# A change to a kernel

A Trainium2 kernel in Tile. Each change is traced through the code before it is run; then its result is given, and at the end why.

## The inputs

From the reference program:

~~~python
D_MODEL = 1024
BATCH = 1
SEQ = 512
DEPTH = 1
CHUNK = 64
Q_BLOCK = 128
PLE_DIM = 256
D_FF = 4 * D_MODEL
EPS = 1e-6
GLA_HEADS = 4
GLA_DK = D_MODEL // 16
GLA_DV = D_MODEL // 8
GLA_GATE_RANK = 16
GLA_TAU = 16.0
GLA_WIDTH = GLA_HEADS * GLA_DV
MLA_HEADS = 8
MLA_NOPE = 64
MLA_ROPE = 32
MLA_V = 64
MLA_QK = MLA_NOPE + MLA_ROPE
MLA_Q_RANK = 256
MLA_KV_RANK = 128
MLA_WIDTH = MLA_HEADS * MLA_V
ROPE_THETA = 10000.0
D_MIX = GLA_WIDTH + MLA_WIDTH
IN_SPLITS = (GLA_HEADS * GLA_DK, GLA_HEADS * GLA_DK, GLA_WIDTH, GLA_GATE_RANK,
             GLA_WIDTH, MLA_Q_RANK, MLA_KV_RANK, MLA_ROPE)
D_IN = (GLA_HEADS * GLA_DK * 2 + GLA_WIDTH * 2 + GLA_GATE_RANK
        + MLA_Q_RANK + MLA_KV_RANK + MLA_ROPE)
DEPTH_2 = 2
N_MIXERS = 2
POOL_WINDOWS = (2, 4, 8, 16)
POOL_GROUPS = len(POOL_WINDOWS)
POOL_GW = D_MODEL // POOL_GROUPS
N_HEADS = 16
HEAD_DIM = D_MODEL // N_HEADS
LEFT_CHUNKS = 8
BAND_CHUNKS = LEFT_CHUNKS + 1
BAND = BAND_CHUNKS * CHUNK
REL_CLIP = 256
def setup_inputs(seed=0):
    out = dict(first_inputs(seed))
    for name, value in second_inputs(seed + 1).items():
        if name != "x":
            out[name + "_2"] = value
    return out
def setup_inputs(seed=0):
    import zlib
    import numpy as np
    out = dict(_drawn_inputs(seed))
    spreads = {}
    factors = {'gla_gate_b': 2.862,
     'mla_q_norm': 5.756,
     'mla_kv_norm': 3.155,
     'qk_norm_q': 5.426,
     'qk_norm_k': 5.377,
     'ple_norm': 4.417,
     'b_ple_gate': 4.48,
     'mix_norm_2': 5.76,
     'ffn_norm_2': 4.712,
     'pool_b_2': 4.63,
     'attn_q_norm_2': 8.0,
     'attn_k_norm_2': 8.0,
     'attn_rel_bias_2': 8.0,
     'ffn_conv_b_2': 6.759}
    for name, (base, spread) in spreads.items():
        noise = np.random.default_rng([zlib.crc32(name.encode()), seed]).standard_normal(out[name].shape)
        drawn = base * np.exp(spread * noise) if base else spread * noise
        out[name] = __import__('jax').numpy.asarray(drawn.astype(out[name].dtype))
    for name, factor in factors.items():
        out[name] = (out[name] * factor).astype(out[name].dtype)
    return out
~~~

## The kernel

This version passes the check below. Parts that the changes do not touch are left out, as marked.

~~~python
from contextlib import ExitStack
import numpy as np
import concourse.bass as bass
import concourse.tile as tile
from concourse import mybir
from concourse._compat import with_exitstack
F32 = mybir.dt.float32
F32R = mybir.dt.float32r
I32 = mybir.dt.int32
AF = mybir.ActivationFunctionType
OP = mybir.AluOpType
AX = mybir.AxisListType
P = 128
T = 512
NT = T // P
# ... lines 16 to 21 left out
LEVELS = (64, 32, 16, 8, 4, 2, 1)
# ... lines 23 to 25 left out
RC1 = 6.28125
RC2 = 0.00193500518798828125
RC3 = TWO_PI - RC1 - RC2
MAGIC = 12582912.0
def groups(n, most):
    k = -(-n // most)
    size = [n // k + (i < n % k) for i in range(k)]
    at, out = 0, []
    for s in size:
        out.append(list(range(at, at + s)))
        at += s
    return out
QG1 = [1] * (FF1 // P // 4)
QG2 = [1] + [2] * (FF2 // P // 4 - 1) + [1] * 2
PHASES = (("b11", 0, True, "a11"), ("b21", 1, True, "a12"), ("n3", 2, True, "sum"), ("n2", 0, False, "sum"),
          ("n1", 0, False, "low"), ("b22", 0, False, "sum"), ("t4", 3, True, "a22"))
ORDER = (2, 0, 1, 3, 6, 4, 5)
LOADS = (("sum", 0, -3, (2,)), ("a11", 0, 1, ()), ("a12", 1, 2, ()), ("low", 2, 2.5, (3,)), ("a22", 3, 4, ()))
ADDED = {2: 3, 3: 1}
GIVEN = {0: "a11", 1: "a12", 4: "low", 5: "sum", 6: "a22"}
COLS = {}
ncol = 0
for _name, _n in (
    ("attn_norm", 8), ("mlp_norm", 8), ("ple_norm", 8), ("b_ple", 8), ("mix0", 8), ("mix1", 8), ("ffn0", 8),
    ("ffn1", 8), ("pool_b", 8), ("pool_s", 8), ("q_norm", 2), ("kv_norm", 1), ("mla_gq", 1), ("mla_gk", 1),
    ("att_gq", 1), ("att_gk", 1), ("cw0", 66), ("cw1", 66), ("cb0", 22), ("cb1", 22),
):
    COLS[_name] = ncol
    ncol += _n
class Pace:
    def __init__(self):
        self.free = dict.fromkeys(("tensor", "vector", "scalar", "gpsimd", "sync"), 0.0)
        self.ready, self.open, self.banks, self.table = {}, {}, [0.0] * 8, None
        self.mine, self.again, self.step = set(), set(), 0
    def allot(self, tile):
        self.ready[tile.tensor.name] = self.banks.pop(0)
        self.open[tile.tensor.name] = (0, 0.0)
    def give_up(self, n):
        for name in sorted(self.open, key=lambda k: self.open[k][0])[-n:]:
            self.banks.append(self.open.pop(name)[1])
    @staticmethod
    def size(x):
        return int(np.prod(x.shape[1:]))
    def note(self, engine, op, args, kw):
        aps = [x for x in list(args) + list(kw.values()) if hasattr(x, "tensor") and hasattr(x, "free_size")]
        outs = aps[:1] + ([kw["accum_out"]] if kw.get("accum_out") is not None else [])
        ins = aps[1:] + (aps[:1] if op == "copy_predicated" else [])
        n, m = self.size(outs[0]), max([self.size(x) for x in ins], default=0)
        if engine == "tensor":
            if op == "transpose":
                cost = 0.109
# ... lines 77 to 83 stand in the diff
            if any(n > 1 and x.free_size() == 1 for x in ins):
                cost += 0.063
        elif engine == "scalar":
            cost = 0.09 + n / 1190 + (0.093 if len(outs) > 1 or hasattr(kw.get("scale"), "tensor") else 0)
        elif op == "dma_start":
            cost = 1.0 if engine == "gpsimd" else outs[0].shape[0] * n * 4 / 360e3
        elif engine == "gpsimd":
            cost = 0.23 + 0.165 * n if kw.get("op") == OP.pow else 0.1 + n / (350 if ins else 1400)
        if engine == "scalar":
            f = next((str(x) for x in args if isinstance(x, mybir.ActivationFunctionType)), "")
            if any(f.endswith(x) for x in ("Exp", "Ln", "Sin", "Silu", "Sigmoid")) and f != self.table:
                self.table = f
                cost += 1.28
        needs = ins + [x for x in outs if x.tensor.name not in self.mine or engine != "tensor"]
        start = max([self.free[engine]] + [self.ready.get(x.tensor.name, 0.0) for x in needs])
        if engine == "tensor":
            self.mine.add(outs[0].tensor.name)
            if outs[0].tensor.name in self.again:
                start = max(start, self.open.get(outs[0].tensor.name, (0, 0.0))[1])
        self.free[engine] = start + cost
        self.step += 1
        if engine != "tensor":
            for x in ins:
                if x.tensor.name in self.open:
                    self.open[x.tensor.name] = (self.step, start + cost + 0.08)
        for x in outs:
            self.ready[x.tensor.name] = start + cost + (2.0 if engine == "sync" else 7.0 if op == "dma_start" else 0.08)
class Engine:
    def __init__(self, pace, name, real):
        self.pace, self.name, self.real = pace, name, real
    def __getattr__(self, op):
        call = getattr(self.real, op)
        def issue(*args, **kw):
            self.pace.note(self.name, op, args, kw)
            return call(*args, **kw)
        return issue
class Engines:
    def __init__(self, pace, nc):
        for name in pace.free:
            setattr(self, name, Engine(pace, name, getattr(nc, name)))
class Norm:
    def __init__(self, gain):
        self.gain, self.xs, self.acc, self.count = gain, [None] * KD, None, 0
        self.only, self.keep = gain in ("mlp_norm", "ffn0", "ffn1"), gain in ("ffn0", "ffn1")
        self.ms = self.r = self.R = None
        self.low, self.blocks = [None] * 4, {p[0]: [None] * 4 for p in PHASES}
        self.plain = False
    def has(self, k):
        return lambda: self.xs[k] is not None
    def has_r(self):
        return self.r is not None
    def has_row(self):
        return self.R is not None
class Quad:
    def __init__(self, src):
        self.src, self.tile, self.first, self.own, self.plain = src, {}, False, False, False
class Block:
    NS, N3, NSM = 59, 8, 48
    NW, NL = 4, 7
    AHEAD_M, AHEAD_A = (1, 1), (4, 2)
    SLACK = -0.1
# ... lines 145 to 151 stand in the diff
        self.pace = Pace()
        self.tc, self.nc, self.a = tc, Engines(self.pace, tc.nc), a
        self.sp = ctx.enter_context(tc.tile_pool(name="sp", bufs=1))
        self.pp = ctx.enter_context(tc.tile_pool(name="pp", bufs=1, space=bass.MemoryType.PSUM))
        ctx.enter_context(tc.manual_schedule())
        self.tasks, self.issued = [], 0
        self.units, self.loaded, self.ready_units = [], {}, {}
        self.n_load = self.n_split = self.n_use = self.n_free = 0
        self.banks = 0
        self.done, self.lazy, self.help, self.most = set(), self.LAZY[0], self.HELP[0], 3
    def spawn(self, gen, prio):
        self.issued += 1
        self.tasks.append([(prio, self.issued), gen, None])
        self.step(self.tasks[-1])
    def step(self, task):
        try:
            task[2] = next(task[1])
        except StopIteration:
            self.tasks = [u for u in self.tasks if u is not task]
    def drive(self):
        ready = self.pace.ready
        while self.tasks:
            for t in sorted(self.tasks, key=lambda t: t[0]):
                while callable(t[2]) and t[2]() and t in self.tasks:
                    self.step(t)
            able = [(max([ready.get(x.tensor.name, 0.0) for x in t[2]], default=0.0), t) for t in self.tasks
                    if not callable(t[2])]
            if not able:
                if any(callable(t[2]) and t[2]() for t in self.tasks):
                    continue
                assert not self.tasks, "tasks wait for each other"
                return
            now = self.pace.free["tensor"] + self.SLACK
            best = min([(t[0], t) for at, t in able if at <= now], default=None, key=lambda e: e[0])
            self.step(best[1] if best else min(able, key=lambda e: (e[0], e[1][0]))[1])
    def has(self, what):
        return lambda: what in self.done
    def room(self, most=None):
        most = self.ROOM if most is None else most
        return lambda: self.banks <= most
    def slot(self, name, dt=F32, shape=(P, T)):
        return self.sp.tile(list(shape), dt, tag="s2", bufs=self.NS, name=name)
    def slot3(self, name, dt=F32, shape=(P, 768)):
        return self.sp.tile(list(shape), dt, tag="s3", bufs=self.N3, name=name)
    def small(self, name, n, dt=F32):
        return self.sp.tile([P, 16], dt, tag="sm", bufs=self.NSM, name=name)[:, :n]
    def bank(self, name):
        self.banks += 1
        assert self.banks <= 8
        t = self.pp.tile([P, T], F32, tag="ps", bufs=8, name=name)
# ... lines 202 to 206 left out
    def col(self, name, i=0, rows=slice(0, P)):
        c = COLS[name] + i
        return self.cols[rows, c:c + 1]
    def plan_loads(self):
        self.loads, known = [], set()
        for n, u in enumerate(self.units):
            if not isinstance(u[0], str):
                self.loads.append((n, n, u[0], u[1], None, ()))
            elif u[1] not in known:
                known.add(u[1])
                for name, block, at, more in LOADS:
                    at = -5 if u[1].first and name == "sum" else at
                    self.loads.append((n + at, u[1], u[1].src[block], 1024, name, more))
# ... lines 220 to 238 left out
    def split_unit(self):
# ... lines 240 to 251 left out
        for cs in (slice(0, cols // 2), slice(cols // 2, cols)):
            nc.scalar.activation(h[:, cs], t[:, cs], AF.Copy)
            self.sub(l[:, cs], t[:, cs], h[:, cs].bitcast(F32))
# ... lines 255 to 273 left out
    def unit(self, *shape):
# ... lines 275 to 278 left out
        assert cols == shape[0] * shape[1], (cols, shape)
        self.got = tuple(t[:, :cols].rearrange("p (k n) -> p k n", k=shape[0]) for t in self.ready_units.pop(n))
# ... lines 281 to 284 left out
    def first(self, aps, **cost):
        p = self.pace
        n, at = p.size(aps[0]), max(p.ready.get(x.tensor.name, 0.0) for x in aps)
        done = {e: max(p.free[e], at) + c[0] + n * c[1] + c[2] for e, c in cost.items()}
# ... lines 289 to 292 left out
    def mul(self, out, a, b):
        e = self.first((out, a, b), vector=(0.07, 1 / 960, 0), gpsimd=(0.1, 1 / 430, self.help))
        getattr(self.nc, e).tensor_mul(out, a, b)
    def scaled(self, out, src, col):
        if self.first((out, src, col), vector=(0.13, 1 / 1920, 0), scalar=(0.18, 1 / 1190, self.TURN)) == "vector":
            self.nc.vector.tensor_scalar(out, src, col, None, op0=OP.mult)
        else:
            self.nc.scalar.activation(out, src, AF.Copy, scale=col)
    def copy(self, out, ps):
        if self.first((out, ps), vector=(0.07, 1 / 960, self.TURN), scalar=(0.09, 1 / 1190, 0)) == "vector":
            self.nc.vector.tensor_copy(out, ps)
        else:
            self.nc.scalar.activation(out, ps, AF.Copy)
    def mm3(self, out, a, b, start, stop):
        mm = self.nc.tensor.matmul
        mm(out, a[0], b[0], start=start, stop=False, skip_group_check=True)
        mm(out, a[0], b[1], start=False, stop=False, skip_group_check=True)
        mm(out, a[1], b[0], start=False, stop=stop, skip_group_check=True)
    def hilo(self, name, src, scale=None, rows=P, cols=T):
# ... lines 312 to 314 left out
        if scale is None:
            nc.scalar.activation(hh, src, AF.Copy)
            nc.vector.tensor_sub(ll, src, hh.bitcast(F32))
        else:
            nc.scalar.activation(hh, src, AF.Copy, scale=scale)
# ... lines 320 to 325 left out
    def fm(self, ps, unit, acts, at=0, n=None):
        n = n or unit[0].shape[1]
        for k in range(n):
            yield lambda: acts[k] is not None
            yield [*unit, *acts[k]]
            self.mm3(ps, (unit[0][:, at + k], unit[1][:, at + k]), acts[k], k == 0, k == n - 1)
# ... lines 332 to 345 left out
    def prep(self, norm, d, x, row=True):
# ... lines 347 to 349 left out
    def prep_blocks(self, norm, d, x, row=True):
        k, col = d % 4, self.col(norm.gain, d)
        L, R = slice(0, T // 2), slice(T // 2, T)
# ... lines 353 to 357 left out
    def blocks_low(self, norm, k, x, col, h, l):
        L, R = slice(0, T // 2), slice(T // 2, T)
# ... lines 360 to 371 left out
        self.nc.scalar.activation(h, n, AF.Copy, scale=col)
        self.nc.vector.scalar_tensor_tensor(l, n, col, h.bitcast(F32), op0=OP.mult, op1=OP.subtract)
        norm.blocks["n1"][k] = h, l
    def blocks_high(self, norm, k, x, col, h, l):
        nc = self.nc
        L, R = slice(0, T // 2), slice(T // 2, T)
# ... lines 378 to 383 left out
        nc.scalar.activation(n, x, AF.Copy, scale=col)
# ... lines 385 to 395 left out
        nc.scalar.activation(t[:, L], n[:, L], AF.Copy)
        nc.vector.tensor_sub(t[:, R], n[:, L], t[:, L].bitcast(F32))
        norm.blocks["t4"][k] = t[:, L], t[:, R]
    def square(self, norm, x, row=True, late=True):
# ... lines 400 to 409 left out
    def stats(self, norm, row):
# ... lines 411 to 415 left out
        ps = self.bank("pst")
        for j in range(NT):
            nc.tensor.matmul(ps[:, j:j + 1], norm.acc[:, j * P:(j + 1) * P], self.ones[:, :1], start=True, stop=True,
                             skip_group_check=True)
# ... lines 420 to 428 left out
        for j in range(NT):
            if late:
                nc.scalar.activation(dg[:, j * P:(j + 1) * P], self.ident, AF.Copy, scale=norm.r[:, j:j + 1])
# ... lines 432 to 436 left out
        ps = self.bank("psr")
        nc.tensor.matmul(ps, self.ones, dg, start=True, stop=True)
        R = self.slot("R")
        nc.scalar.activation(R, ps, AF.Copy)
        self.free()
        norm.R = R
    def add_to(self, m, ps, after):
        yield lambda: self.x[m] is not None
        yield [ps, self.x[m]]
        if after == self.store and m == KD - 1:
            for cs in (slice(0, T // 2), slice(T // 2, T)):
                self.nc.vector.tensor_add(self.x[m][:, cs], self.x[m][:, cs], ps[:, cs])
                self.nc.sync.dma_start(self.a["out"][m][:, cs], self.x[m][:, cs])
# ... lines 450 to 456 left out
    def units_mix(self):
        a = self.a
        u = [(a["w_ckv"][0], 1024), (a["w_cq"][0], 1024), (a["w_cq"][1], 1024), (a["w_misc"][0], 512)]
        for ft in range(2):
            u += [(a["w_gqk"][i], 1024) for i in (ft, 2 + ft)]
            u += [(a[w][i], 1024) for w in ("w_gv", "w_gr") for i in (2 * ft, 2 * ft + 1)]
        out = [(a["w_out"][i], 1024) for i in range(8)]
        return u + out
    def mix_start(self, norm):
# ... lines 466 to 473 left out
        ps = self.bank("warm")
# ... lines 475 to 515 left out
        def later():
# ... lines 517 to 521 left out
            nc.vector.tensor_mul(self.gkc[:96], self.col("mla_gq", rows=slice(0, 96)),
                                 self.col("mla_gk", rows=slice(0, 96)))
            yield from self.rope_tables(pi, inv)
        return later()
    def rope_tables(self, pi, inv):
# ... lines 527 to 545 left out
        for i, key in enumerate("qk"):
            t = self.slot("rope" + key)
            for m, src in enumerate((c, s)):
                dst = t[:, m * 128:(m + 1) * 128].rearrange("p (j h i) -> p j h i", j=NT, h=2)
                g = self.rows[:, 128 + 32 * i:160 + 32 * i].rearrange("p (h i) -> p h i", h=2)
                sv = src.rearrange("p (j i) -> p j i", j=NT)
                for h in range(2):
                    v.tensor_mul(dst[:, :, h, :], sv, g[:, None, h, :].to_broadcast([P, NT, 16]))
            self.rope[key] = (t[:, :128].rearrange("p (j n) -> p j n", j=NT), t[:, 128:256].rearrange("p (j n) -> p j n", j=NT))
        self.done.add("rope")
    def latent(self, i, ps, norm):
# ... lines 557 to 562 left out
        else:
            t = self.slot("misc")
            s.activation(t[:48], ps[:48], AF.Copy)
# ... lines 566 to 572 left out
    def lat_stats(self, norm):
        nc, v = self.nc, self.nc.vector
        ps = self.bank("pls")
        for g, tiles in enumerate((self.lat[:1], self.lat[1:])):
            for j in range(NT):
                for i, t in enumerate(tiles):
                    nc.tensor.matmul(ps[:, g * NT + j:g * NT + j + 1], t[2][:, j * P:(j + 1) * P], self.ones[:, :1],
                                     start=i == 0, stop=i == len(tiles) - 1, skip_group_check=True)
# ... lines 581 to 598 left out
    def rotate(self, out, src, tab, j, n):
        v = self.nc.vector
        C, S = (t[:, j] if j is not None else t for t in tab)
# ... lines 602 to 604 left out
        if j is not None:
            C = C[:, None, :].to_broadcast([P, n, 32])
            S = S[:, None, :].to_broadcast([P, n, 32])
# ... lines 608 to 611 left out
    def mla(self, norm):
# ... lines 613 to 615 left out
        yield [t[2] for t in self.lat]
# ... lines 617 to 619 left out
        ps = self.bank("pkr")
# ... lines 621 to 626 left out
        v.tensor_mul(ks, ps[:, :128].rearrange("p (j i) -> p j i", j=NT), norm.r[:, :, None].to_broadcast([P, NT, 32]))
# ... lines 628 to 634 left out
        vm, km = [None] * NT, [self.slot3("km", shape=(P, 8, 96)) for j in range(NT)]
        qm = [self.slot3("qm", shape=(P, 8, 96)) for j in range(NT)]
        qscale = [self.small("qs", 8) for j in range(NT)]
        parts = [0]
        def keys(j, pk, pv):
# ... lines 640 to 643 left out
            s.activation(vm[j], pv, AF.Copy, scale=self.f[:, j:j + 1])
# ... lines 645 to 654 left out
            v.tensor_mul(km[j][:, :, :64], pk.rearrange("p (h i) -> p h i", h=8), ck[:, :, None].to_broadcast([P, 8, 64]))
            self.free()
            v.tensor_mul(km[j][:, :, 64:], krot[:, j, None, :].to_broadcast([P, 8, 32]),
                         rk[:, :, None].to_broadcast([P, 8, 32]))
            parts[0] += 1
        def queries(g, j, ps):
            hs = slice(4 * g, 4 * g + 4)
            yield [ps]
            s.activation(qm[j][:, hs], ps[:, :384].rearrange("p (h i) -> p h i", h=4), AF.Copy)
# ... lines 664 to 693 left out
        def heads():
            for pr in range(4):
# ... lines 696 to 698 left out
                for h in (2 * pr, 2 * pr + 1):
                    for src, sc in ((qm, None), (km, self.gkc[:96])):
# ... lines 701 to 706 left out
                        if sc is None:
                            s.activation(t, ps[:96], AF.Copy)
                        else:
                            s.activation(t, ps[:96], AF.Copy, scale=sc)
# ... lines 711 to 718 left out
    def attend(self, pr, vals, scale, bias, name, ahead, scored):
# ... lines 720 to 724 left out
        def tile_of_queries(t):
            n = (t + 1) * P
            yield self.room(5)
            yield [t for e in qk for pair in e for t in pair]
            pss = [self.bank(name + "sc") for h in range(2)]
            qs = slice(t * P, (t + 1) * P)
# ... lines 731 to 737 left out
            nb, sums, rs = (self.small(name + x, 2) for x in ("nb", "su", "rs"))
# ... lines 739 to 766 left out
            v.reciprocal(rs, sums)
            for h in range(2):
                self.scaled(pts[h][:, :n], pts[h][:, :n], rs[:, h:h + 1])
# ... lines 770 to 785 left out
            for u in side:
                for k in range(u + 1):
                    for h in range(2):
                        nc.tensor.matmul(ob[h * 64:(h + 1) * 64, u * P:(u + 1) * P], vals(k, h),
                                         turned[u][h][:, k * P:(k + 1) * P], start=k == 0, stop=k == u,
                                         skip_group_check=True)
                del turned[u]
            count[1] += len(side)
        def finish():
            yield lambda: count[1] == NT
            yield [ob]
            self.att[pr] = self.hilo("om", ob)
            self.free()
        for t in (3, 2, 1, 0):
            yield lambda: count[0] - count[1] < ahead and count[0] - count[2] < scored
# ... lines 801 to 804 left out
    def gla_inputs(self, norm, ft):
        v = self.nc.vector
        def finish(i, ps):
# ... lines 808 to 815 left out
            (self.gk if i else self.gq)[ft] = t
# ... lines 817 to 821 left out
            yield from self.fm(ps, unit, norm.xs)
            self.used(ps)
            self.spawn(finish(i, ps), 0)
    def gla_values(self, norm, ft):
        v, s = self.nc.vector, self.nc.scalar
        for which in range(2):
            yield self.room(self.ROOM - 1)
            pss = [self.bank("pgv") for b in range(2)]
            yield from self.tm(norm.xs, pss)
            yield norm.has_r
            dst = [self.slot("gg" if which else "vg") for b in range(2)]
            for j in range(NT):
                cs = slice((j % 2) * 256, (j % 2 + 1) * 256)
                s.activation(dst[j // 2][:, cs], pss[j // 2][:, cs], AF.Silu if which else AF.Copy, scale=norm.r[:, j:j + 1])
            self.free(2)
            if which:
                for t in dst:
                    t4 = t.rearrange("p (h i) -> p h i", h=4)
                    self.mul(t4, t4, self.rows[:, None, :128].to_broadcast([P, 4, 128]))
                self.gg[ft] = dst
            else:
                self.vg[ft] = dst
    def gla_gate(self):
        nc, v, s = self.nc, self.nc.vector, self.nc.scalar
        yield lambda: self.gl is not None
        zs = []
        for b in range(2):
            yield self.room(6)
            yield [self.gl, self.w2]
            ps = self.bank("pz")
            for c in range(2):
                j = 2 * b + c
                nc.tensor.matmul(ps[:, c * 256:(c + 1) * 256], self.gl[32:49, j * P:(j + 1) * P], self.w2[32:49],
                                 start=True, stop=True, skip_group_check=True)
            yield [ps]
            na, z = self.slot("na"), self.slot("lz")
            s.activation(na, ps, AF.Abs)
            v.tensor_scalar(z, ps, 0.0, None, op0=OP.min)
            self.free()
            zs.append((na, z))
        self.gl = None
        for na, z in zs:
            s.activation(na, na, AF.Exp, scale=-1.0)
        for na, z in zs:
            s.activation(na, na, AF.Ln, bias=self.ones[:, :1])
        la = []
        for na, z in zs:
            yield [na, z]
            v.tensor_sub(z, z, na)
            yield [z]
            h, l = self.slot("lah", F32R), self.slot("lal", F32R)
# ... lines 873 to 886 stand in the diff
        yield [qk]
        pd = self.bank("pd")
        for j in range(NT):
            nc.tensor.matmul(pd[:, 2 * j:2 * j + 2], qk[:, j * P:(j + 1) * P], self.halves, start=True, stop=True,
                             skip_group_check=True)
        diag = self.small("diag", 8)
        v.tensor_copy(diag, pd[:, :8])
        self.free()
        del qk
        dec, sct, out = {}, {}, []
# ... lines 897 to 903 stand in the diff
                    yield self.room(7)
                    yield [h, l, self.gla_m[i]]
                    ps = self.bank("pe")
                    nc.tensor.matmul(ps[:, :n], h, self.gla_m[i][:, :n], start=True, stop=False)
                    nc.tensor.matmul(ps[:, :n], l, self.gla_m[i][:, :n], start=False, stop=True)
                    e = self.slot("dec")
                    s.activation(e[:, :n], ps[:, :n], AF.Exp)
                    self.free()
                    es.append(e)
                q, k, kk = gq[:, js], gk[:, js], []
# ... lines 914 to 930 stand in the diff
                self.mul(c[:, P:2 * P], es[2][:, P:2 * P], k)
                v.tensor_copy(c[:, 2 * P:2 * P + 1], es[2][:, P - 1:P])
                dec[j] = kk, c
        def scores():
            for j in range(NT):
                yield lambda: j in dec and len(sct) < self.SCT
                sc = self.slot("sct")
                self.mul(sc[:, :2 * P].rearrange("p (h t) -> p h t", h=2), self.ident[:, None, :].to_broadcast([P, 2, P]),
                         diag[:, 2 * j:2 * j + 2, None].to_broadcast([P, 2, P]))
# ... lines 940 to 951 stand in the diff
                        v.copy_predicated(
                            sc[:, :2 * P].rearrange("p (c n a b) -> p c n a b", c=2, a=2, b=hb)[:, :, :, 1, :],
                            mk[:, None].to_broadcast([P, 2, 64 // hb, hb]),
                            ps[:, at:at + P].rearrange("p (c n b) -> p c n b", c=2, b=hb))
                    self.free()
                sct[j] = sc
                self.scored += 1
        def finish(b, ou):
            yield lambda: self.gg[ft] is not None
            yield [ou]
            sq = self.slot("osq")
            s.activation(sq, ou, AF.Square)
            yield [sq]
            ss = self.small("oss", 4)
            v.tensor_reduce(ss, sq.rearrange("p (h i) -> p h i", h=4), axis=AX.X, op=OP.add)
            v.tensor_scalar(ss, ss, 1.0 / 128, EPS, op0=OP.mult, op1=OP.add)
            ro = self.power("ro", ss, 4)
            yield [ro]
            on = self.slot("on")
            for hd in range(4):
                hs = slice(hd * P, (hd + 1) * P)
                v.scalar_tensor_tensor(on[:, hs], ou[:, hs], ro[:, hd:hd + 1], self.gg[ft][b][:, hs], op0=OP.mult, op1=OP.mult)
            yield self.room(7)
            yield [on]
            og = self.og[2 * ft:2 * ft + 2]
            ps = self.bank("pot")
            for h in range(2):
                for c in range(2):
                    nc.tensor.transpose(ps[:, h * 256 + c * P:h * 256 + (c + 1) * P], on[:, c * 256 + h * P:c * 256 + (h + 1) * P],
                                        self.ident)
            bs = slice(b * 256, (b + 1) * 256)
            for h in range(2):
                s.activation(og[h][0][:, bs], ps[:, h * 256:(h + 1) * 256], AF.Copy)
            for h in range(2):
                v.tensor_sub(og[h][1][:, bs], ps[:, h * 256:(h + 1) * 256], og[h][0][:, bs].bitcast(F32))
            self.free()
            out.append(b)
            if len(out) == 2:
                self.done.add(f"gla{ft}")
        self.spawn(decays(), self.PG + ft)
        self.spawn(scores(), self.PG + ft)
        yield lambda: self.vg[ft] is not None
        states = [self.slot("state") for i in range(2)]
        for t in states:
            nc.gpsimd.memset(t[:, :2 * P], 0.0)
        for h in range(2):
            self.og.append((self.slot("ogh", F32R), self.slot("ogl", F32R)))
        for j in range(NT):
            state, new = states[j % 2], states[(j + 1) % 2]
            yield lambda: j in sct
            c = dec.pop(j)[1]
            vs = [self.vg[ft][j // 2][:, (j % 2) * 256 + h * P:(j % 2) * 256 + (h + 1) * P] for h in range(2)]
# ... lines 1004 to 1014 left out
            for h in range(2):
                hs = slice(h * P, (h + 1) * P)
                nc.tensor.matmul(ps[:, hs], sct[j][:, hs], vs[h], start=h == 0, stop=False, skip_group_check=True)
            if j:
                nc.tensor.matmul(ps[:, :2 * P], c[:, :P], state[:, :2 * P], start=False, stop=True, skip_group_check=True)
# ... lines 1020 to 1026 left out
            if j + 1 < NT:
# ... lines 1028 to 1030 left out
                for h in range(2):
                    nc.tensor.matmul(ps[h * 64:(h + 1) * 64, :P], kd[:, h * 64:(h + 1) * 64], vs[h], start=True, stop=True,
                                     skip_group_check=True)
                for h in range(2):
                    rs, hs = slice(h * 64, (h + 1) * 64), slice(h * P, (h + 1) * P)
                    if j:
                        v.scalar_tensor_tensor(new[rs, hs], state[rs, hs], c[rs, 2 * P:2 * P + 1], ps[rs, :P], op0=OP.mult,
                                               op1=OP.add)
                    else:
                        v.tensor_copy(new[rs, hs], ps[rs, :P])
                self.free()
    def part_out(self, acts, after=lambda m: None):
        n = len(acts)
        for u in range(n):
            yield from self.unit(8, 128)
            unit = self.got
            for i in range(8 // n):
                yield self.room()
                ps = self.bank("pw")
                yield from self.fm(ps, unit, acts, i * n, n)
                if i == 8 // n - 1:
                    self.used(ps)
                self.spawn(self.add_to(8 // n * u + i, ps, after), 0)
    def load_x(self, name):
        tiles = [self.slot(name) for d in range(KD)]
        for d in range(KD):
            self.nc.sync.dma_start(tiles[d], self.a["xT"][d])
        return tiles
    def mix(self, norm, after):
        self.att = [None] * 4
        self.lat, self.kr_raw, self.gl, self.wu = [None] * 3, None, None, None
        self.gq, self.gk, self.vg, self.gg, self.og, self.la = [None] * 2, [None] * 2, [None] * 2, [None] * 2, [], None
        later = self.mix_start(norm)
        self.spawn(self.splitter(), 0)
        self.spawn(later, 4)
        self.spawn(self.mla_weights(), 5)
        self.spawn(self.mla(norm), self.PM)
        self.spawn(self.gla_gate(), self.PG)
        for ft in range(2):
            self.spawn(self.gla(ft), self.PG + ft)
        for i in range(4):
            n = 128 if i < 3 else 64
            yield from self.unit(8, n)
            unit = self.got
            yield self.room()
            ps = self.bank("pl")
            yield from self.fm(ps if i < 3 else ps[:64], unit, norm.xs)
            self.used(ps)
            self.spawn(self.latent(i, ps, norm), 0)
        for ft in range(2):
            yield from self.gla_inputs(norm, ft)
            yield from self.gla_values(norm, ft)
        norm.xs = unit = None
        self.x = [None] * KD
        def load():
            last = self.freed_by[-1]
            for d in range(KD):
                yield [last]
                self.x[d] = last = self.slot("x")
                self.nc.sync.dma_start(last, self.a["xT"][d])
        self.spawn(load(), 1)
        yield lambda: None not in self.att[:2] and "gla0" in self.done
        yield from self.part_out(self.og[:2] + self.att[:2])
        yield self.has("gla1")
# ... lines 1095 to 1101 stand in the diff
        q, left = -1, sum(sizes)
        for g, n in enumerate(sizes):
            for i in range(n):
                left -= 1
                if q < 0:
                    order.append((q, 0))
                    units += plain
                elif q in more:
                    quads[q].plain = True
                    for at in (2, 3, 0, 1):
                        order.append((q, at))
                        units.append((quads[q].src[at], 1024))
                else:
                    most = 0 if q == 0 else -(-len(wait) // (n - i)) if left else len(wait) - 2
                    quads[q].first, quads[q].own = q == (0 in more), q == 0 or left + most == 0
                    for at, ph in enumerate(ORDER):
                        order.append((q, ph))
                        units.append(("quad", quads[q], ph))
                        for _ in range(((5, 2, 6, 3) if i and q > 1 + (0 in more) else (5, 6, 4, 3))[:min(most, len(wait))].count(at)):
                            order.append(wait[0][:2])
                            units.append(wait.pop(0)[2])
                q += 1
            for w in wait:
                order.append(w[:2])
                units.append(w[2])
            wait = [("down", (g, u), x) for u, x in enumerate(downs[g])]
        for w in wait:
            order.append(w[:2])
            units.append(w[2])
        return units, order, quads
    def first_tiles(self, norm, take, acts):
        yield self.room(3)
        ps = [self.bank("pf") for w in range(4)]
        for u in range(4):
            yield from self.unit(8, P)
            unit = self.got
            for k in range(2 * u, 2 * u + 2):
                yield lambda: norm.xs[k] is not None
                for w in range(4):
                    yield [*unit, *norm.xs[k]]
                    i = 4 * (k % 2) + w
                    self.mm3(ps[w], (unit[0][:, i], unit[1][:, i]), norm.xs[k], k == 0, k == KD - 1)
            self.used(ps[3])
        self.spawn(self.first_out(norm, ps, take, acts), -2)
    def first_out(self, norm, ps, take, acts):
        rows = [[self.slot3("qr")[:, :T] for w in range(2)] for r in range(2)]
        yield norm.has_row
        for w in range(4):
            yield [ps[w], norm.R]
            take(rows[w // 2][w % 2], ps[w], norm.R)
            self.free()
            if w % 2:
                self.spawn(self.finish(acts, rows, w // 2, 0), -1)
    def plain_row(self, norm, ps, take, acts, rows, r, at):
# ... lines 1156 to 1161 left out
        self.spawn(self.finish(acts, rows, r, at), -1)
    def quads(self, norm, order, quads, sizes, last, after, take, finish, late=None):
# ... lines 1164 to 1168 left out
        ps = quad = rows = None
        for what, i in order:
# ... lines 1171 to 1178 left out
            if quads[what].plain:
                at = what + 1 - group.index(group[what + 1])
# ... lines 1181 to 1193 left out
                if i % 2:
                    self.spawn(self.plain_row(norm, ps, take, acts[group[what + 1]], rows, i // 2, at), -2)
# ... lines 1196 to 1204 left out
            if quad is None:
                if late is not None and what == sum(sizes) - 2:
                    self.spawn(late(), 5)
                ps, quad = [None] * 5, {"norm": norm, "take": take, "rows": [None, None], "left": [2, 2],
                                        "acts": acts[group[what + 1]], "at": what + 1 - group.index(group[what + 1])}
# ... lines 1210 to 1230 left out
    def quad_step(self, i, ps, quad, own):
        s, v = self.nc.scalar, self.nc.vector
        yield [ps[4 if i == 5 and own else PHASES[i][1]]]
        if i in (0, 3, 4):
            name = {0: "c1", 3: "u2", 4: "u4"}[i]
            t = self.slot(name)
            s.activation(t, ps[0], AF.Copy)
# ... lines 1238 to 1271 left out
    def quad_row(self, quad, r, half, src):
# ... lines 1273 to 1277 left out
        cs = slice(half * T // 2, (half + 1) * T // 2)
        for w in range(2):
            quad["take"](quad["rows"][r][w][:, cs], src[:, w * (T // 2):(w + 1) * (T // 2)], norm.R[:, cs])
        quad["left"][r] -= 1
        if quad["left"][r] == 0:
            self.spawn(self.finish(quad["acts"], quad["rows"], r, quad["at"]), -1)
# ... lines 1284 to 1294 left out
    def units_mlp(self):
        a = self.a
        at, downs = 0, []
        for n in QG1:
            downs.append([(a["w_down"][at + i], 1024) for i in range(4 * n)])
            at += 4 * n
# ... lines 1301 to 1303 left out
    def mlp(self, norm, after):
# ... lines 1305 to 1307 left out
        def finish(acts, rows, r, i):
            for w in range(2):
# ... lines 1310 to 1314 left out
                s.activation(h, z, AF.Copy)
# ... lines 1316 to 1323 left out
        ps = self.bank(name)
# ... lines 1325 to 1333 left out
        tiles = [self.slot("pin") for d in range(2)]
# ... lines 1335 to 1339 left out
    def project(self):
        proj = [None] * KD
        def keep(m, ps):
            yield [ps]
            proj[m] = self.slot("proj")
            self.nc.scalar.activation(proj[m], ps, AF.Copy)
# ... lines 1346 to 1379 left out
    def pool(self, norm, after):
# ... lines 1381 to 1394 left out
        def keep(g, b, ps):
            yield [ps]
            for c in range(2):
                s.activation(us[2 * b + c][g // 2][:, (g % 2) * 256:(g % 2 + 1) * 256], ps[:, c * 256:(c + 1) * 256], AF.Copy)
            self.free()
            kept[0] += 1
        for u in range(2):
            yield from self.unit(4, 256)
            unit = self.got
            for gg in range(2):
                g = 2 * u + gg
                yield norm.has(2 * g + 1)
                for b in range(2):
# ... lines 1408 to 1410 left out
                    for c in range(2):
                        js = slice((2 * b + c) * P, (2 * b + c + 1) * P)
                        for k in range(2):
                            x = norm.xs[2 * g + k]
                            self.mm3(ps[:, c * 256:(c + 1) * 256], (x[0][:, js], x[1][:, js]),
                                     (unit[0][:, gg * 2 + k], unit[1][:, gg * 2 + k]), k == 0, k == 1)
# ... lines 1417 to 1429 left out
        for m in range(KD):
# ... lines 1431 to 1434 left out
            for j in range(NT):
                n = PW if j < NT - 1 else P
                nc.tensor.matmul(ps[:, j * P:j * P + n], us[j][m // 4][:, (m % 4) * P:(m % 4 + 1) * P],
                                 pmat(m // 2, j == 0)[:, :n], start=j == 0, stop=j == NT - 1, skip_group_check=True)
            self.spawn(finish(m, ps), 0)
    def units_ffn(self, L):
        a = self.a
        at, downs = 0, []
        for n in QG2:
            downs.append([(a[f"w_fo{L}"][at + i], 1024) for i in range(2 * n)])
            at += 2 * n
# ... lines 1446 to 1449 left out
    def ffn(self, L, norm, after):
        v, s = self.nc.vector, self.nc.scalar
        cw = [lambda i, t=t: self.col(f"cw{L}", t * 22 + i) for t in range(3)]
        def finish(acts, rows, r, i):
# ... lines 1454 to 1469 left out
            for w, b in enumerate(gates.pop((i, id(acts)))):
                y = rows[0][w]
                yield [b, y]
                self.mul(y, y, b)
# ... lines 1474 to 1476 left out
        yield from self.quads(norm, *self.order["ffn", L], QG2, 2, after, self.mul, finish)
# ... lines 1478 to 1485 left out
    def attention(self, norm, after):
        nc, v, s = self.nc, self.nc.vector, self.nc.scalar
        self.att, self.qk, self.va, self.heads, self.free_heads = [None] * 8, {}, {}, {}, 2
        gc = self.small("agc", 1)
        v.scalar_tensor_tensor(gc, self.col("att_gq"), 8.0, self.col("att_gk"), op0=OP.mult, op1=OP.mult)
        ex, half = [], (slice(0, 64), slice(64, P))
        def heads():
            for pr in range(8):
# ... lines 1494 to 1497 left out
                kk = None
                for h in range(2):
                    nc.gpsimd.memset(ql[h][half[1 - h]].bitcast(F32), 0.0)
                for w in range(2):
# ... lines 1502 to 1507 left out
                    if w == 0:
                        for h, o in ((0, 0), (1, 1), (0, 1), (1, 0)):
                            s.activation(qh[h][half[o]], ps[half[h]], AF.Copy)
                        for h in range(2):
                            v.tensor_sub(ql[h][half[h]], ps[half[h]], qh[h][half[h]].bitcast(F32))
                    else:
                        kk = [self.slot("akk", F32R) for h in range(2)]
                        for h in range(2):
                            s.activation(kk[h][half[h]], ps[half[h]], AF.Copy, scale=gc[half[h]])
                        for h in range(2):
                            v.scalar_tensor_tensor(kk[h][half[1 - h]], ps[half[h]], gc[half[h]],
                                                   kk[h][half[h]].bitcast(F32), op0=OP.mult, op1=OP.subtract)
                    self.free()
                self.heads[pr] = [[(qh[h], kk[h]), (ql[h], kk[h])] for h in range(2)]
        def norms(g, w, b, ps):
# ... lines 1523 to 1525 left out
            if w == 0:
                s.activation(t, ps, AF.Copy)
# ... lines 1528 to 1533 left out
            v.tensor_add(ssv, ssv, ex[0][:, 2 * b:2 * b + 2, None].to_broadcast([P, 2, 4]))
            c = self.power("ac", ss, 8)
            if w:
                yield [c]
                v.tensor_mul(t.rearrange("p (h i) -> p h i", h=8), ps.rearrange("p (h i) -> p h i", h=8),
                             c[:, :, None].to_broadcast([P, 8, 64]))
                self.free()
            self.qk[g, w, b] = (t, c)
        def keep(g, b, ps):
# ... lines 1543 to 1548 left out
            for c in range(2):
                cs = slice(c * 256, (c + 1) * 256)
                s.activation(t[:, cs], ps[:, cs], AF.Copy, scale=norm.r[:, 2 * b + c:2 * b + c + 1])
# ... lines 1552 to 1580 left out
        yield lambda: None not in self.att[:4]
        yield from self.part_out(self.att[:4])
        yield lambda: None not in self.att[:6]
        yield from self.part_out(self.att[4:6])
        yield lambda: None not in self.att
        yield from self.part_out(self.att[6:], after)
        self.att = self.va = self.qk = None
    QUADS = ("mlp", "ffn0", "ffn1")
    STAGES = ("mix", "mlp", "ple", "pool", "ffn0", "att", "ffn1")
    GAIN = dict(mix="attn_norm", mlp="mlp_norm", ple="ple_norm", pool="mix0", ffn0="ffn0", att="mix1", ffn1="ffn1")
    def everything(self, stages):
        nc, a = self.nc, self.a
        units = dict(mix=self.units_mix, mlp=self.units_mlp, ple=self.units_ple, pool=self.units_pool,
                     ffn0=lambda: self.units_ffn(0), att=self.units_att, ffn1=lambda: self.units_ffn(1))
# ... lines 1595 to 1611 left out
        nc.scalar.activation(warm, self.ones[:, :1], AF.Copy)
        self.spawn(self.main(stages), 9)
        self.drive()
    def main(self, stages):
        run = dict(mix=self.mix, mlp=self.mlp, ple=self.ple, pool=self.pool, att=self.attention,
                   ffn0=lambda *x: self.ffn(0, *x), ffn1=lambda *x: self.ffn(1, *x))
        rows = dict(pool=False, att=False)
# ... lines 1619 to 1646 left out
def pack_fm(w, kts):
    k, m = w.shape
    t = w.reshape(k // P, P, m // P, P)[kts]
    return np.ascontiguousarray(t.transpose(2, 1, 0, 3)).reshape(m // P, P, len(kts) * P)
def pack_tm(w, n=512, ks=2):
    k, m = w.shape
# ... lines 1653 to 1660 left out
def pack_quads(w):
    k, q = w.shape[:2]
# ... lines 1663 to 1667 left out
def pack_downs(w, tiles, sizes):
    at, parts = 0, []
    for n in sizes:
        parts.append(list(range(at, at + n * tiles)))
        at += n * tiles
    return pack_parts(w, parts)
def decay_matrix():
    j, i = np.arange(P)[:, None], np.arange(P)[None, :]
    out = []
    for h in LEVELS:
# ... lines 1678 to 1682 left out
def level_mask():
    s = np.arange(P)[:, None]
    out = []
    for h in LEVELS:
# ... lines 1687 to 1700 left out
def lay_out(x, p, positions, attn_norm, w_in, gla_gate_w2, gla_gate_b, gla_out_norm, mla_q_norm, mla_w_uq, mla_kv_norm,
# ... lines 1702 to 1710 left out
    gq, gk, gv, gl, gr, cq, ckv, kr = np.split(w, np.cumsum([256, 256, 512, 16, 512, 256, 128]), axis=1)
# ... lines 1712 to 1715 left out
    o["w_gqk"] = np.concatenate([pack_fm(gq, all8), pack_fm(gk, all8)])
# ... lines 1717 to 1732 left out
        both = np.stack([w.reshape(DM, -1, 2, P) for w in (ffn_w_val_2[L], ffn_w_gate_2[L])], 2)
# ... lines 1734 to 1751 left out
    ):
        t = columns(np.ascontiguousarray(val))
        cols[:, COLS[name]:COLS[name] + t.shape[1]] = t
# ... lines 1755 to 1760 left out
def kernel(**inputs):
# ... lines 1762 to 1766 left out
    for name, a in laid.items():
        arrays[f"in_{name}"] = a
        aps[name] = nc.dram_tensor(f"in_{name}", a.shape, mybir.dt.from_np(a.dtype), kind="ExternalInput").ap()
    aps["out"] = nc.dram_tensor("out_0_dram", (KD, P, T), F32, kind="ExternalOutput").ap()
# ... lines 1771 to 1775 left out
~~~

## The check

Each version is built for the chip and then run in the instruction-level simulator with its race detector on. The run must end, and the outputs must be finite and agree with the reference within bounds. A version can fail by a data race, a semaphore race, a deadlock, NaN or inf, wrong values, a read of memory that it has not written, or a refusal by the build. The simulator fills memory that was never written with NaN and refuses most reads of bytes that still belong to an earlier tile. Tile gives a tile its slot at its first write; tiles of one tag take their slots in the order in which the code first writes them, while other ready work may be reordered; a deadlock over slots is found when the kernel is built.

## Change 1, to the kernel above

~~~diff
--- before.py
+++ after.py
@@ -77,7 +77,7 @@
             elif ins[0].dtype == F32R:
                 cost = max(0.054, n / 2400)
             else:
-                cost = max(0.214, n / 600) * (0.5 if outs[0].shape[0] == 64 else 1)
+                cost = max(0.214, n / 600) * (0.5 if 64 in (outs[0].shape[0], ins[0].shape[0]) else 1)
         elif engine == "vector":
             fast = op in ("tensor_copy", "tensor_scalar") and all(x.space == "SB" or "SB" in str(x.space) for x in aps)
             cost = 0.068 + (m if op == "tensor_reduce" else n) / (1920 if fast else 960)
@@ -145,7 +145,7 @@
     ROOM = 6
     PM, PG = 2, 3
     LAZY = 3, 2
-    DEC, SCT = 1, 1
+    DEC, SCT = 2, 1
     LATE = 2.0
     HELP, TURN = (0.0, 1e3), 1.0
     def __init__(self, ctx, tc, a):
@@ -873,14 +873,11 @@
             s.activation(h, z, AF.Copy, scale=1.0 / 16)
             v.scalar_tensor_tensor(l, z, 1.0 / 16, h.bitcast(F32), op0=OP.mult, op1=OP.subtract)
             la.append((h, l))
-        self.qpad = [self.slot("gqt") for i in range(2)]
-        for t in self.qpad:
-            nc.gpsimd.memset(t, 0.0)
         self.la, self.scored = la, 0
     def gla(self, ft):
         nc, v, s = self.nc, self.nc.vector, self.nc.scalar
         yield lambda: self.la is not None and self.gq[ft] is not None and self.gk[ft] is not None
-        gq, gk, qpad = self.gq[ft], self.gk[ft], self.qpad
+        gq, gk = self.gq[ft], self.gk[ft]
         qk = self.slot("qk")
         self.mul(qk, gq, gk)
         yield self.room(7)
@@ -897,7 +894,7 @@
         def decays():
             for j in range(NT):
                 js = slice(j * P, (j + 1) * P)
-                yield lambda: self.scored == NT * ft + j and len(dec) < self.DEC
+                yield lambda: self.scored >= NT * ft + j - 1 and len(dec) < self.DEC
                 h, l = (t[:, (j % 2) * 256 + ft * P:(j % 2) * 256 + ft * P + P] for t in self.la[j // 2])
                 es = []
                 for i, n in enumerate((512, 384, 256)):
@@ -914,17 +911,12 @@
                 for i, n in enumerate((4, 3)):
                     yield [es[i]]
                     ev = es[i][:, :n * P].rearrange("p (l t) -> p l t", l=n)
-                    b = self.slot("gkt")
-                    self.mul(b[:, :n * P].rearrange("p (l t) -> p l t", l=n), ev, k[:, None, :].to_broadcast([P, n, P]))
-                    kk.append(b)
-                    for l_ in range(n):
-                        hb = LEVELS[4 * i + l_]
-                        ev = es[i][:, l_ * P:(l_ + 1) * P].rearrange("p (n a b) -> p n a b", a=2, b=hb)[:, :, 1, :]
-                        qv = q.rearrange("p (n a b) -> p n a b", a=2, b=hb)[:, :, 1, :]
-                        for c in range(2):
-                            rs = slice(c * 64, c * 64 + 64)
-                            dst = qpad[i][rs, l_ * P + c * 64:l_ * P + c * 64 + 64].rearrange("p (n b) -> p n b", b=hb)
-                            self.mul(dst, ev[rs], qv[rs])
+                    pair = []
+                    for name, x in (("gkt", k), ("gqt", q)):
+                        b = self.slot(name)
+                        self.mul(b[:, :n * P].rearrange("p (l t) -> p l t", l=n), ev, x[:, None, :].to_broadcast([P, n, P]))
+                        pair.append(b)
+                    kk.append(pair)
                 yield [es[2]]
                 c = self.slot("gcd")
                 self.mul(c[:, :P], es[2][:, :P], q)
@@ -940,12 +932,15 @@
                 kk = dec[j][0]
                 for i, ls in enumerate((range(4), range(4, 7))):
                     yield self.room(6)
-                    yield [qpad[i], kk[i]]
+                    yield kk[i]
                     ps = self.bank("plv")
                     for l in ls:
-                        cs = slice((l - 4 * i) * P, (l - 4 * i + 1) * P)
-                        nc.tensor.matmul(ps[:, cs], kk[i][:, cs], qpad[i][:, cs], start=True, stop=True,
-                                         skip_group_check=True)
+                        cs, at = slice((l - 4 * i) * P, (l - 4 * i + 1) * P), (l - 4 * i) * P
+                        for c in range(2):
+                            rs = slice(c * 64, c * 64 + 64)
+                            qv = kk[i][1][rs, cs].rearrange("p (n a b) -> p n a b", a=2, b=LEVELS[l])[:, :, 1, :]
+                            nc.tensor.matmul(ps[:, at + c * 64:at + c * 64 + 64], kk[i][0][rs, cs], qv, start=True, stop=True,
+                                             skip_group_check=True)
                     for l in ls:
                         hb, at = LEVELS[l], (l - 4 * i) * P
                         mk = self.mask[:, l * 64:(l + 1) * 64].rearrange("p (n b) -> p n b", b=hb)
@@ -1095,7 +1090,7 @@
         yield from self.part_out(self.og[2:])
         yield lambda: None not in self.att
         yield from self.part_out(self.att[2:], after)
-        self.att = self.og = self.gg = self.vg = self.gq = self.gk = self.la = self.qpad = None
+        self.att = self.og = self.gg = self.vg = self.gq = self.gk = self.la = None
     @staticmethod
     def units_quads(plain, src, downs, sizes, more=()):
         quads, units, order, wait = [Quad(src[4 * i:4 * i + 4]) for i in range(sum(sizes) - 1)], [], [], []
~~~

### Trace

1. The hunks, in order.
- `Pace.note`: the tensor cost is halved also when `ins[0].shape[0]` is 64. This is an estimate, and it steers task choice.
- `DEC` goes from 1 to 2.
- `gla_gate`: the two `gqt` tiles in `self.qpad` (tag "s2") and their gpsimd memsets are removed.
- `gla`: the local `qpad` goes.
- `decays`: the gate becomes `self.scored >= NT * ft + j - 1 and len(dec) < self.DEC`.
- `decays`: each level group i writes two full-height tiles, `gkt` and `gqt`, and `kk` holds pairs.
- `scores`: each level's one matmul of contraction 128 becomes two of contraction 64, on partitions 0-63 and 64-127, both writing the bank `plv`.
- `mix`: the clearing of `self.qpad` goes.

2. Cost hunk. Are all the names it uses bound? For tensor ops `ins = aps[1:]`, and `ins[0]` was already read for its dtype. `64 in (outs[0].shape[0], ins[0].shape[0])` is ordinary Python. For the new matmuls `ins[0]` is `kk[i][0][rs, cs]`, shape [64, 128], so the cost is max(0.214, 64/600) * 0.5 = 0.107. Emission order can move, and so can the engine that `first` picks for `sub`, `mul`, `scaled` and `copy`.

3. Removed names. Does any printed line still read `qpad`? The printed uses were the memset, the local in `gla`, the writes in `decays`, the operands and yield in `scores`, and the clearing in `mix`; each is in the diff. Left-out ranges cannot be read, but every stretch touching the padded tiles is shown. This closes.

4. Unwritten data. For i = 0, n = 4, both new tiles are written in columns 0 to 511. For i = 1, n = 3, columns 0 to 383. The scores read `cs` from (l - 4i)*128 for 128 columns: l = 0 reads 0-127, l = 3 reads 384-511, l = 4 reads 0-127 of the second pair, l = 6 reads 256-383. All were written on all 128 partitions by `self.mul(b[:, :n * P]...)`. The zeros from the old memsets are no longer needed, because each product now contracts over one head's 64 partitions only. No NaN enters here.

5. Shape and value of the new product. Level l = 0 has hb = 64. `qv` is `kk[i][1][rs, cs]` viewed as (n=1, a=2, b=64) with a = 1: 64 partitions, 64 columns. Level 3 has hb = 8: n = 8, b = 8, 64 columns. Level 6 has hb = 1: n = 64, b = 1, 64 columns with a step of two elements. The output is `ps[:, at + c * 64:at + c * 64 + 64]`, [128, 64].
The old layout put head c's 64 selected columns at `l_ * P + c * 64`, with zeros on the other head's rows. The reader still takes `ps[:, at:at + P].rearrange("p (c n b) -> p c n b", c=2, b=hb)`. The numbers match the old ones algebraically, and 4 levels times 128 columns fill 512 fp32, exactly one bank.

6. Flags. Both matmuls use `start=True, stop=True`. The second clears the written-bits of the whole bank but not the data, and nothing accumulates onto earlier columns. Values would stand, provided the writes land undisturbed.

7. Where do the two matmuls run in the array? For c = 0 the operands start at partition 0 with 64 rows, so row groups 0 and 1. For c = 1 they start at partition 64, so row groups 2 and 3. Both outputs start at partition 0 and cover all 128 columns of the array. These are two different row tiles of one tiling mode.

The Trainium skill, on its TensorE page, says matmuls in distinct row groups run concurrently, with starts about 4 ns apart. For l = 0 the pair is c = 0 into columns 0-63 and c = 1 into columns 64-127 of one `plv`. Both hit the same bank in all four quadrants. For a middle level, l = 2, columns 256-319 and 320-383 of that bank are hit; for l = 6, columns 256-319 and 320-383 of the second `plv`.

8. Does anything order the two? They are adjacent on the TensorE queue, with no yield, no wait and no other engine's access between them. The Trainium skill's PSUM page says different row tiles cannot access one PSUM bank at the same time, that the ISA does not prevent it, and that software must synchronise them. It reports that two such writes into one bank and quadrant raise PSUM_COLLISION at four or more fp32 columns per matmul. Here there are 64 columns.

Does Tile insert the missing wait? Within one tensor, two TensorE instructions get queue order only, which is enough except across row tiles, and the safe form gives each row tile its own PSUM tile. Both halves share `ps`, so no line closes this. In-order start and completion does not prevent the overlap, since concurrent row tiles stream together. The conflict recurs in every pass: c = 0 to c = 1 within a level, then c = 1 of level l to c = 0 of level l + 1 in the same group. The removed version used all 128 rows for each matmul, so its row groups always conflicted and this could not arise.

9. Gate on `scored`. For ft = 0, j = 0 needs scored >= -1, true at once; j = 1 needs scored >= 0; j = 3 needs scored >= 2. For ft = 1, j = 0 needs scored >= 3, so the second pair may begin before the first has finished its fourth block. Does this break shared storage? The padded tiles shared between trips are gone and each trip owns its pairs, so the looser gate overwrites nothing. Progress holds too: `scores` waits for `j in dec` and `len(sct) < self.SCT`, and `decays` for j needs `NT * ft + j - 1` scored blocks and fewer than `DEC` entries in `dec`, which `gla` pops once `j in sct`. This gate makes no cycle.

10. Slots. Before, two padded tiles stayed through the mixer, and one trip held three `dec`, two `gkt` and one `gcd`. Now a trip holds three `dec`, four pair tiles and one `gcd`, and a finished trip of five tiles can stand beside it. Against that, two permanent slots are returned, so the growth is about five of 59. The complete live count needs the left-out lines, and the total cannot be formed. A slot deadlock stays possible but unshown.

11. Engine rules for the rest. `self.mul` on [128, n, 128] with a broadcast second input runs on vector or gpsimd, all in SBUF from partition 0. The moving operand is fp32 with 64 columns, below the limit, and lhsT and rhs start on the same partition, 0 or 64. The operands are legal.

12. Weighing. The values, the initialisation and the new gate hold up. The first fault is the pair of row-tile matmuls writing one `plv` bank with nothing to order them, present at the first level of the first trip on every schedule. Slot exhaustion ranks below it, as merely possible. The forecast is that the run will be stopped by a PSUM bank conflict between two TensorE writes.

Verdict before the run: it fails with a data race (chance of passing: 14 in 100).

### Result

The version failed with a data race.

~~~text
PsumBankConflict: PSUM bank conflict (core 0): PE WRITE(plv_1104) and the earlier PE WRITE(plv_1104) both use PSUM bank 3, partitions 0-31, and nothing orders them: the earlier instruction is PE instruction #398 and engine PE is only synchronized with PE instructions through #371. PSUM collision: two Tensor Engine matmuls from different row tiles (stationary operands at SBUF partitions 0 and 64, tiling mode 64x128) write the same PSUM bank quadrant (partitions 0-127 and 0-127) without ordering. The PE array runs different row tiles of one tiling mode concurrently; on trn2 this is NRT error 1004 (PSUM_COLLISION) at 4 or more fp32 columns per matmul and silently wrong sums at 1-2 columns.
Prior Instruction I-1105 :  PE Matmult wait:S[Pool_49]>=25 out=[dt.float32@plv_1104_set:[[512, 128], [1, 64]]] in=[dt.float32@gqt_1033_set+64:[[512, 64], [1, 64]], dt.float32@gkt_1031_set:[[512, 64], [1, 128]]] start_tensor_calc=True stop_tensor_calc=True tile_size=(64, 128) tile_position=(0, 0) 
Current Instruction I-1106 :  PE Matmult out=[dt.float32@plv_1104_set+64:[[512, 128], [1, 64]]] in=[dt.float32@gqt_1033_set+32832:[[512, 64], [1, 64]], dt.float32@gkt_1031_set+32768:[[512, 64], [1, 128]]] start_tensor_calc=True stop_tensor_calc=True tile_size=(64, 128) tile_position=(64, 0) 
~~~

## Trying a fix

Steps 7 and 8 name this fault: I-1105 at tile_position (0, 0) and I-1106 at (64, 0) are level 0's two head products, both in plv_1104, bank 3. A repair must give each row tile its own PSUM bank, keeping the 64-row contractions.

~~~diff
--- before.py
+++ after.py
@@ -932,7 +932,7 @@
                 kk = dec[j][0]
                 for i, ls in enumerate((range(4), range(4, 7))):
-                    yield self.room(6)
+                    yield self.room(5)
                     yield kk[i]
-                    ps = self.bank("plv")
+                    pss = [self.bank("plv") for c in range(2)]
                     for l in ls:
                         cs, at = slice((l - 4 * i) * P, (l - 4 * i + 1) * P), (l - 4 * i) * P
@@ -940,14 +940,15 @@
                             rs = slice(c * 64, c * 64 + 64)
                             qv = kk[i][1][rs, cs].rearrange("p (n a b) -> p n a b", a=2, b=LEVELS[l])[:, :, 1, :]
-                            nc.tensor.matmul(ps[:, at + c * 64:at + c * 64 + 64], kk[i][0][rs, cs], qv, start=True, stop=True,
+                            nc.tensor.matmul(pss[c][:, at + c * 64:at + c * 64 + 64], kk[i][0][rs, cs], qv, start=True, stop=True,
                                              skip_group_check=True)
                     for l in ls:
                         hb, at = LEVELS[l], (l - 4 * i) * P
                         mk = self.mask[:, l * 64:(l + 1) * 64].rearrange("p (n b) -> p n b", b=hb)
-                        v.copy_predicated(
-                            sc[:, :2 * P].rearrange("p (c n a b) -> p c n a b", c=2, a=2, b=hb)[:, :, :, 1, :],
-                            mk[:, None].to_broadcast([P, 2, 64 // hb, hb]),
-                            ps[:, at:at + P].rearrange("p (c n b) -> p c n b", c=2, b=hb))
-                    self.free()
+                        for c in range(2):
+                            v.copy_predicated(
+                                sc[:, c * P:(c + 1) * P].rearrange("p (n a b) -> p n a b", a=2, b=hb)[:, :, 1, :],
+                                mk,
+                                pss[c][:, at + c * 64:at + c * 64 + 64].rearrange("p (n b) -> p n b", b=hb))
+                    self.free(2)
                 sct[j] = sc
                 self.scored += 1
~~~

Each live plv bank now receives only one head's row tile, and its next tenant waits for the vector reads. Each copy still selects the same 64 columns. room(5) plus two banks reaches at most seven of eight, as before, if no other task takes a bank between the test and the allocation, and free(2) returns both. Remaining risks are a cycle over banks, or s2 slots exhausted by a shifted emission order. The failing version did get through the build, so these weigh little. Chance of passing: 85 in 100.

The patched version passed the check.

The run confirms that separate banks end the conflict, on no chip but in the simulator; the hunks were not tested apart. The patch cures the fault. It gives up a bank of headroom per level group and issues two `copy_predicated` per level for one. The try's "must give each row tile its own PSUM bank" is false: waiting for the vector reads of one head before the other's matmuls would also order them.

## Why change 1 failed

The deciding rule is in the message and on the Trainium skill's PSUM page: different row tiles may not access one PSUM bank at once, and software must order them. Disjoint columns do not help, since another address in the same bank and quadrant still collides.

Before the change, the zero-padded `qpad` let one matmul contract all 128 rows, so no second row tile existed.

On a chip, that page reports error 1004 from four fp32 columns per matmul.

The trace in hindsight. The forecast was right, and steps 7 and 8 decided it.

Step 10's growth of five can be redone from the printed lines for a single `gla`. Before, a building trip peaked at six, with two permanent `gqt`: eight. With `DEC` = 2, a building trip peaks at eight and a finished one keeps four pair tiles and one `gcd`: thirteen. That count leaves out the overlap that step 9 allows, where the trips of ft = 1 start before the fourth block of ft = 0 is scored, so more can be live there. It also leaves out the `gcd` of a popped trip, which `gla` still reads through `c` while a later trip is built, so five is the growth by this count alone and no bound on the live tiles.

Step 10's slot doubt rested on left-out lines. The failing version was stopped by the race detector, which runs after the build, so no slot deadlock stopped it. The patched version keeps the same `DEC`, gate and tiles of tag "s2", and it built and passed too.

To carry over. When a change splits one matmul's contraction into partition halves, check whether the resulting row tiles write the same PSUM bank and quadrant; disjoint columns and queue order do not separate them.
